# A change to a kernel

A Trainium2 kernel in raw Bass. Each change is traced through the code before it is run; then its result is given, and at the end why.

## The inputs

From the reference program:

~~~python
D_MODEL = 1024
BATCH = 1
SEQ = 256
DEPTH = 2
A_HEADS = 4
A_HEAD_DIM = 128
D_A = A_HEADS * A_HEAD_DIM
CHUNK = 128
B_GROUPS = 4
D_B = D_MODEL - D_A
B_CONV = 3
D_IN_AB = 2 * D_A + 3 * D_B
D_RNN = D_MODEL
LRU_HEADS = 8
LRU_HEAD_DIM = D_RNN // LRU_HEADS
C_CONV = 4
LRU_C = 8.0
N_GROUPS = 4
EXPERTS_PER_GROUP = 8
N_EXPERTS = N_GROUPS * EXPERTS_PER_GROUP
TOP_K = 2
D_EXPERT = 512
MOE_BLOCK = 128
N_EVEN = (DEPTH + 1) // 2
N_ODD = DEPTH // 2
EPS = 1e-6
POOL_WINDOWS = (2, 4, 8, 16)
POOL_GROUPS = len(POOL_WINDOWS)
POOL_GROUP_DIM = D_MODEL // 8
POOL_DIM = POOL_GROUPS * POOL_GROUP_DIM
POOL_WMAX = max(POOL_WINDOWS)
HEAD_DIM = 64
N_Q_HEADS = D_MODEL // 128
N_KV_HEADS = 2
GQA_GROUP = N_Q_HEADS // N_KV_HEADS
ATTN_DIM = N_Q_HEADS * HEAD_DIM
KV_DIM = N_KV_HEADS * HEAD_DIM
WINDOW = 128
BLOCK = 128
ROPE_THETA = 500000.0
ROT_DIM = HEAD_DIM // 4
N_BRANCHES = 2
IN_DIM = POOL_DIM + ATTN_DIM + 2 * KV_DIM + N_BRANCHES * D_MODEL
D_FF = 2816
def setup_inputs(seed=0):
    out = dict(first_inputs(seed))
    for name, value in second_inputs(seed + 1).items():
        if name != "x":
            out[name + "_2"] = value
    return out
def setup_inputs(seed=0):
    import zlib
    import numpy as np
    out = dict(_drawn_inputs(seed))
    spreads = {}
    factors = {'c_b_a': 8.0,
     'c_b_x': 5.849,
     'moe_b_rg': 4.089,
     'q_norm_2': 8.0,
     'k_norm_2': 8.0,
     'sinks_2': 46.118}
    for name, (base, spread) in spreads.items():
        noise = np.random.default_rng([zlib.crc32(name.encode()), seed]).standard_normal(out[name].shape)
        drawn = base * np.exp(spread * noise) if base else spread * noise
        out[name] = __import__('jax').numpy.asarray(drawn.astype(out[name].dtype))
    for name, factor in factors.items():
        out[name] = (out[name] * factor).astype(out[name].dtype)
    return out
~~~

## The kernel

This version passes the check below. Parts that the changes do not touch are left out, as marked.

~~~python
import numpy as np
import concourse.bass as bass
from concourse import mybir
from concourse.alu_op_type import AluOpType as ALU
F32 = mybir.dt.float32
I32 = mybir.dt.int32
BF16 = mybir.dt.bfloat16
F32R = mybir.dt.float32r
ACTF = mybir.ActivationFunctionType
X = mybir.AxisListType.X
P = 128
D = 1024
KD = D // P
T = 256
# ... lines 15 to 18 left out
N_GROUPS, PER_GROUP = 4, 8
N_EXP = N_GROUPS * PER_GROUP
D_EXP = 512
FE = D_EXP // P
CAP = 32
QUAD = P // CAP
QUADS = N_EXP // QUAD
D_FF = 2816
GF = 2
N_GRP = D_FF // P // GF
# ... lines 29 to 37 left out
CHUNK = 256
RING_F = KD * CHUNK
EXP_F = KD * D_EXP
WORK_F = 8912
SCRATCH_F = 10080
def constant_table():
    i = np.arange(P)
    parts = [("ident", np.eye(P)), ("ones", np.ones((P, P))), ("mean", np.full((P, P), 1.0 / D))]
# ... lines 46 to 48 left out
    parts.append(("iota", np.tile(np.arange(CAP, dtype=np.float64), (P, 1))))
    parts.append(("rank", np.tile(PER_GROUP - np.arange(PER_GROUP), (P, 1))))
# ... lines 51 to 56 left out
    parts.append(("rcount", np.tile(cnt.reshape(1, -1), (P, 1))))
# ... lines 58 to 60 left out
    where, at = {}, 0
    for name, v in parts:
        where[name] = (at, v.shape[1])
        at += v.shape[1]
    return where, np.concatenate([v for _, v in parts], axis=1).astype(np.float32)
def small_layout():
    cols = [("norm_mix_g", 2 * KD), ("norm_ffn_g", 2 * KD), ("norm_final_g", KD),
# ... lines 68 to 72 left out
    where, at = {}, 0
    for name, n in cols:
        where[name] = (at, n)
        at += n
    return where, at
def dense_chunks():
    def cols(n, l, c0, w=CHUNK):
# ... lines 80 to 119 left out
    def up(self, *event):
        self.n += self.step
        self.at[event] = self.n
        return self.sem
# ... lines 124 to 128 left out
    def wait_ge(self, signal, *event):
        value = signal.value(event)
        if self.seen.get(signal.name, 0) < value:
            self.seen[signal.name] = value
            self.e.wait_ge(signal.sem, value)
def build(nc, a, out, known):
    G, V, S, TE = nc.gpsimd, nc.vector, nc.scalar, nc.tensor
    PE, ACT, DVE, POOL, SP = (Waiting(e) for e in (nc.tensor, nc.scalar, nc.vector, nc.gpsimd, nc.sync))
    mm = nc.tensor.matmul
# ... lines 138 to 142 left out
    products = signal("products")
    rounded = signal("rounded")
    acted = signal("acted")
    remainder = signal("remainder")
    vec = signal("vec")
# ... lines 148 to 154 left out
    tail_loaded = [[signal(f"tail{x}{f}_loaded", 16) for f in range(4)] for x in range(2)]
# ... lines 156 to 158 left out
    cw, _ = constant_table()
# ... lines 160 to 168 left out
    def k_view(ap, n):
        return ap.rearrange("p (k n) -> p k n", n=n)
    consts, _ = place("consts", n_const)
    small, _ = place("small", n_small)
    xflat, _ = place("xT", KD * T)
# ... lines 174 to 176 left out
    rinv, _ = place("rinv", T + 8)
    root_inverse, rinv, of_token = rinv, rinv[:, 0:T], rinv[:, T:T + TT]
    both = [place(n, KD)[0] for n in ("gain_both", "gain_squared")]
    most_tokens, _ = place("most_tokens", 2, I32)
    zeros, _ = place("zeros", 256, F32)
    zeros = nc.alloc_sbuf_tensor_at("zeros16", [P, 512], BF16, offset=_)[:, :]
    probe, _ = place("probe", 1)
    n_route = KD * (N_GROUPS + N_EXP)
    routers, _ = place("routers", 2 * n_route)
# ... lines 186 to 197 left out
    h_both, _ = place("h_both", 2 * KD * T, F32R, lent_at + 16 * RING_F)
# ... lines 199 to 202 left out
    scratch, _ = place("scratch", SCRATCH_F, F32, ring3_at + 16 * GF * T)
    ps = nc.alloc_psum_tensor("ps", [P, 8, 512], F32)
    bank = [ps[:, b, :] for b in range(8)]
    again_done = {(l, tag): (nc.alloc_semaphore(f"pe_{tag}{l}"), nc.alloc_semaphore(f"act_{tag}{l}"),
                             nc.alloc_semaphore(f"dve_{tag}{l}"),
                             [nc.alloc_semaphore(f"matrix{s}_{tag}{l}") for s in range(RING)],
# ... lines 209 to 234 left out
    y_slots = wk(D)
    silu_g, hid, hidT = ([wk(2 * P) for _ in range(2)] for _ in range(3))
    pick, pick_g, spread = wk(TT * P), wk(TT * P), wk(T)
# ... lines 238 to 297 left out
    for key in halved:
# ... lines 299 to 301 left out
    FIRST = {"ab": ("ab", 0), "lru": ("lru", 0), "f10": ("f10", "g", 0)}
    AS_LOADED = [key for key, _, split in chunks
                 if key in [*FIRST.values()] + [("lru", 8 + c) for c in range(4)] and not split]
# ... lines 305 to 307 left out
        return key[1] in ("d", "wp", "wa") or key[0] in AS_COLUMNS and key[1] in (0, 1)
    def tile_of(ap, key, f):
        if by_rows(key):
            return ap[:, f * D:(f + 1) * D]
        return k_view(ap, CHUNK)[:, :, f * P:(f + 1) * P]
    def half_of(key, f, j):
        ap = w_halves[halves_of[key]][j][:, f * D:(f + 1) * D]
        return ap if by_rows(key) else k_view(ap, P)
# ... lines 316 to 321 left out
    before = dict(zip(STAGES, ["in"] + STAGES))
# ... lines 323 to 335 left out
    hT_free = {"lru": (products, "gather", 0, QUADS - 1, 1),
               "f10": (products, "gather", 1, QUADS - 1, 1)}
    def x_event(s, q):
# ... lines 339 to 341 left out
        return (vec, "mx", int(p[3]), QUADS - 1, q) if p.startswith("moe") else (vec, "x", p, q)
# ... lines 343 to 347 left out
        DVE.seen[vec.name] = vec.n
# ... lines 349 to 353 left out
    whole_h = view(work, 0, KD)
# ... lines 355 to 357 left out
    N_MATRIX = 2 * QUADS * RING
    LAST_PAIR = 2 * QUADS - 1
    def places(l):
# ... lines 361 to 371 left out
        last, after = {}, []
        for n, where in enumerate(taken):
            after.append(last.get(where))
            last[where] = n
        return taken, after, last
    PLACES = [places(l) for l in range(2)]
    def matrix_event(l, pr, s):
        ring, i = PLACES[l][0][pr * RING + s]
        at = {"a": 0, "b": 3, "x": 6, "w": 9}[ring] + i
        return (expert_ring + extra + further_places)[at], (matrix_loaded + extra_loaded + further_loaded)[at]
    FURTHER = [expert_ring[0:3] + expert_ring[4:6] + [extra[EXTRA[l][1][0] // 2]] for l in range(2)]
    def read_by(l, n):
        pr, s = divmod(n, RING)
# ... lines 385 to 390 stand in the diff
    def pe_program(_):
        emptied = [()] * 8
        def claim(b, *by):
            if emptied[b]:
                PE.wait_ge(*emptied[b])
            emptied[b] = by
        def keep_awake(n, b):
            if emptied[b]:
                PE.wait_ge(*emptied[b])
            for _ in range(n):
                mm(bank[b], zeros[:, 0:P], zeros[:, :], start=True, stop=True)
        def triple(o, w, x, start, stop, **kw):
            mm(o, w[0], x[0], start=start, stop=False, **kw)
            mm(o, w[0], x[1], start=False, stop=False, **kw)
            return mm(o, w[1], x[0], start=False, stop=stop, **kw)
        def square_mean(s, b):
            claim(b, acted, "rms", s)
            PE.wait_ge(vec, "ss", s)
            mm(bank[b][:, 0:T], C("mean"), square_sum[:, 0:T], start=True, stop=False)
            ins = mm(bank[b][:, 0:T], C("mean"), square_sum[:, T:2 * T], start=False, stop=True)
            if s in AS_COLUMNS:
                for tt in range(TT):
                    for j in range(2):
                        ins = mm(bank[b][:, T + tt:T + tt + 1], square_sum[:, j * T + tt * P:j * T + (tt + 1) * P],
                                 C("mean")[:, 0:1], start=j == 0, stop=j == 1)
            if s == "f10":
                PE.wait_ge(vec, "final_sum")
                ins = mm(bank[b][:, T:2 * T], C("mean"), final_sum, start=True, stop=True)
            ins.then_inc(products.up("ms", s), 1)
        def tile_products(key, b, ready, x=h_halves, ks=range(KD), between=None):
            w = weights(key)
            for f in range(2):
# ... lines 423 to 425 left out
                for n, k in enumerate(ks):
                    PE.wait_ge(*ready(k))
# ... lines 428 to 430 left out
        def rows_in_steps(key, b, ready, steps, x=h_halves, said=None):
            w = weights(key)
            PE.wait_ge(remainder, key, 1)
            for ks in steps:
                for f in range(2):
                    for k in ks:
                        PE.wait_ge(*ready(k))
                        ins = triple(bank[b][:, f * T:(f + 1) * T], [v[:, f, k, :] for v in w], [v[:, k, :] for v in x],
                                     f == k == 0, False, skip_group_check=True)
# ... lines 440 to 443 left out
        def split_products(key, b, s, between=None):
            w = weights(key)
            for f in range(2):
# ... lines 447 to 449 left out
                for k in range(KD):
                    PE.wait_ge(remainder, "h", s, k)
                    mm(bank[b + f], w[0][:, f, k, :], h_pairs[:, k, :], start=k == 0, stop=False)
                PE.wait_ge(remainder, key, f)
                for k in range(KD):
                    ins = mm(bank[b + f][:, 0:T], w[1][:, f, k, :], h_halves[0][:, k, :], start=False, stop=k == KD - 1)
                ins.then_inc(products.up(key, f), 1)
        def split_by_rows(key, b, s):
            w = weights(key)
            for ks in (range(6), range(6, KD)):
                for f in range(2):
                    PE.wait_ge(rounded, key, f)
                    for k in ks:
                        PE.wait_ge(remainder, "h", s, k)
                        mm(bank[b + f], w[0][:, f, k, :], h_pairs[:, k, :], start=k == 0, stop=False, skip_group_check=True)
            for f in range(2):
                PE.wait_ge(remainder, key, f)
                for k in range(KD):
                    ins = mm(bank[b + f][:, 0:T], w[1][:, f, k, :], h_halves[0][:, k, :], start=False, stop=k == KD - 1,
                             skip_group_check=True)
# ... lines 470 to 492 left out
        def project(s, first, ready, ks=range(KD), x=h_halves, steps=((0, 1, 2, 3, 4, 5), (6, 7))):
# ... lines 494 to 529 left out
        def sums_of_tokens(s, q):
            if q == 2:
                for tt in range(TT):
                    claim(5 * tt, acted, "rms", s, tt)
# ... lines 534 to 536 left out
            x = k_view(square_sum, T) if q == 2 else pair(squares_of_moe, 3)
            for tt in range(TT):
                for j in range(2):
                    ins = mm(bank[5 * tt][:, 0:1], x[:, j, tt * P:(tt + 1) * P], C("mean")[:, 0:1],
# ... lines 541 to 543 left out
        def ab():
            PE.wait_ge(vec, "zeros")
            keep_awake(16, 7)
            claim(1, acted, "v", 0)
            claim(2, acted, "v", 1)
# ... lines 549 to 553 left out
            for j, b in enumerate((3, 4, 5, 6, 7, 1, 3, 4)):
                claim(b, vec, *out_of[j])
# ... lines 556 to 559 left out
                if j == 1:
                    PE.wait_ge(vec, "ws", NA - 1)
                    claim(2, acted, "wsT")
# ... lines 563 to 565 left out
                if j == 6:
                    PE.wait_ge(vec, "ln", 1)
                    claim(0, vec, "ya", 1)
                    claim(2, vec, "ya", 3)
                    for h in range(NA):
                        for c in range(TT):
                            ins = mm(bank[h // 2 * 2][:, (h % 2) * T + c * P:(h % 2) * T + (c + 1) * P],
# ... lines 573 to 575 left out
        def lru():
            wa, wx = (k_view(slot(("lru", n))[:, 0:KD * P], P) for n in ("c_w_a", "c_w_x"))
            def gates(g):
                for m in range(2):
                    b = GATE_BANK[g % 2][m]
                    claim(b, acted, "tanh", g, m)
                    for f in range(2):
                        h = 2 * g + f
                        PE.wait_ge(vec, "xr", h)
                        ins = mm(bank[b][:, f * T:(f + 1) * T], (wa, wx)[m][:, h, :], lru_xr[:, h, :], start=True, stop=True)
                    ins.then_inc(products.up("gate", g, m), 1)
            for j, b in enumerate((0, 1, 2, 0)):
                claim(b, vec, "xr_in", j)
                if j:
                    tile_products(("lru", j), b, h_of("lru"))
                else:
                    first_products("lru", b)
# ... lines 593 to 596 left out
            for j in range(4):
# ... lines 598 to 601 left out
                claim(4 + j, vec, "scaled_gate", j)
                tile_products(("lru", 4 + j), 4 + j, h_of("lru"), between=(lambda: gates(2)) if j == 1 else None)
            project("lru", 8, lambda k: (remainder, "gy", k // 2))
        def whole_by_rows(s, first, ready, x):
            for q in range(3):
                for j in range(2):
                    key = (s, first + j)
                    w = k_view(slot(key), CHUNK)
                    PE.wait_ge(dense_loaded[place_of[key]], *key)
                    for k in ((0, 1, 2, 3), (4, 5), (6, 7))[q]:
                        PE.wait_ge(*ready(k))
                        for f in range(2):
                            ins = mm(bank[1 + j][:, f * T:(f + 1) * T], w[:, k, f * P:(f + 1) * P], x[:, k, :],
# ... lines 615 to 630 stand in the diff
                PE.wait_ge(acted, "whole", "ab", k)
                if k < 2:
                    PE.wait_ge(first_loaded)
                else:
                    PE.wait_ge(dense_loaded[place_of[key]], *key)
                for tt in range(TT):
                    ins = mm(bank[b + tt], whole_h[:, k, tt * P:(tt + 1) * P], w[:, k, :], start=k == 0, stop=False)
            ins.then_inc(products.up(key, 1), 1)
        def moe(l):
            s = f"moe{l}"
            for b in range(4):
                claim(1 + b, acted, "h_tok", l, b)
# ... lines 643 to 649 left out
            claim(7, vec, "ranked", l)
            b7 = bank[7]
            mm(b7[:, 0:N_EXP], C("before"), chosen[:, 0, :], start=True, stop=True)
            mm(b7[:, N_EXP:2 * N_EXP], C("ones"), chosen[:, 0, :], start=True, stop=False)
            mm(b7[:, N_EXP:2 * N_EXP], C("before"), chosen[:, 1, :], start=False, stop=True)
            mm(b7[:, 2 * N_EXP:3 * N_EXP], C("ones"), chosen[:, 0, :], start=True, stop=False)
            mm(b7[:, 2 * N_EXP:3 * N_EXP], C("ones"), chosen[:, 1, :], start=False, stop=True).then_inc(
                products.up("ranked", l), 1)
            PE.wait_ge(acted, "h_tok", l, 3)
            for qd in range(QUADS):
                if qd == QUADS - 1:
# ... lines 661 to 665 left out
        def gather(b):
            for k in range(4 * b, 4 * b + 4):
                for tt in range(TT):
                    ins = mm(bank[b][:, (k % 4) * P:(k % 4 + 1) * P], h_tok[:, tt * D + k * P:tt * D + (k + 1) * P],
                             pick[:, tt * P:(tt + 1) * P], start=tt == 0, stop=tt == TT - 1)
            return ins
        def gate_up(pr, m, matrix, ks=range(KD)):
            half = D_EXP // 2
            for k in ks:
                for x in range(2):
                    w = k_view(matrix[x], D_EXP)
                    for hf in range(2):
                        c = (2 * x + hf) * CAP
                        ins = mm(bank[2 + pr][c:c + CAP, m * half:(m + 1) * half],
# ... lines 680 to 694 stand in the diff
                ins = TE.transpose(bank[b][:, q * P:(q + 1) * P], src[:, q * P:(q + 1) * P], C("ident"))
            return ins
        def combine(b, q):
            for j in range(2):
                ins = mm(bank[b][:, j * T:(j + 1) * T], y_slots[:, (2 * q + j) * P:(2 * q + j + 1) * P], spread,
                         start=True, stop=True)
            return ins
        def quad(l, qd):
            PE.wait_ge(vec, "pick", l, qd)
            claim(0, acted, "xs", l, qd)
            gather(0).then_inc(products.up("gather", l, qd, 0), 1)
            claim(1, vec, "xs", l, qd)
            gather(1).then_inc(products.up("gather", l, qd, 1), 1)
            claim(5, acted, "spread", l, qd)
# ... lines 709 to 712 left out
            for pr in range(2):
                claim(2 + pr, vec, "hid", l, qd, pr)
                for m in range(2):
                    if 2 * qd + pr == LAST_PAIR and m == 1:
                        last_up(l, pr)
                        continue
                    matrix = []
                    for x in range(2):
                        where, event = matrix_event(l, 2 * qd + pr, 2 * m + x)
                        PE.wait_ge(event, l, 2 * qd + pr, 2 * m + x)
                        matrix.append(where)
                    if 2 * qd + pr + m == 0:
                        gate_up(pr, m, matrix, range(KD // 2)).then_inc(products.up("gu", l, 0, 0, "half"), 1)
                        gate_up(pr, m, matrix, range(KD // 2, KD)).then_inc(products.up("gu", l, 0, 0), 1)
                        continue
                    gate_up(pr, m, matrix).then_inc(products.up("gu", l, 2 * qd + pr, m), 1)
                PE.wait_ge(vec, "hid", l, qd, pr)
                claim(4, vec, "hidT", l, qd, pr)
# ... lines 731 to 747 stand in the diff
                if q == 2:
                    PE.wait_ge(vec, "y", l, qd)
                claim(b, vec, "mx", l, qd, q)
                combine(b, q).then_inc(products.up("comb", l, qd, q), 1)
        def last_up(l, pr):
            matrix = [matrix_event(l, LAST_PAIR, 2 + x) for x in range(2)]
            for i in range(2):
                for x in range(2):
                    PE.wait_ge(up_loaded[x][i], l)
# ... lines 757 to 771 stand in the diff
                further(l, "more", 1)
                with TE.If(most > 2 * CAP):
                    further(l, "rest", T // CAP - 2)
        def further(l, tag, passes):
            fp, fa, fv, fm, _ = again_done[l, tag]
            with TE.Fori(0, passes) as p:
                with TE.Fori(0, QUADS) as g:
                    it = p * QUADS + g
                    TE.wait_ge(fv, it * 14 + 4)
                    gather(0).then_inc(fp, 1)
# ... lines 782 to 785 left out
                    for pr in range(2):
# ... lines 787 to 793 left out
                        down_pair(pr, FURTHER[l][4:6]).then_inc(fp, 1)
                    TE.wait_ge(fa, it * 5 + 5)
                    TE.wait_ge(fv, it * 14 + 10)
                    for q, b in enumerate((5, 0, 1, 4)):
                        ins = combine(b, q)
                    ins.then_inc(fp, 1)
                    TE.wait_ge(fv, it * 14 + 14)
        def ffn(s):
            def gate_up_of(g):
                mean_in = ("g", 1) if s == "f10" else None
                for kind, b in GLU_BANK.items():
                    key = (s, kind[0], g)
                    for f in range(2):
                        claim(b + f, *((acted, "part") if key in AS_LOADED else (vec, "joined")), s, kind, g)
                    if key in AS_LOADED:
                        first_products(s, b)
                    else:
                        if (kind, g) == ("gate", 0):
                            split_by_rows(key, b, s)
                            continue
# ... lines 814 to 816 left out
            def down(g):
# ... lines 818 to 820 left out
                last = g == N_GRP - 1
                steps = [(f, k) for f in range(GF) for k in range(KD)]
                if last:
                    steps = [(f, k) for q in range(4) for f in range(GF) for k in (2 * q, 2 * q + 1)]
                    PE.wait_ge(remainder, key, 1)
                for n, (f, k) in enumerate(steps):
                    PE.wait_ge(remainder, key, f)
                    ins = triple(bank[4 + k // 2][:, (k % 2) * T:(k % 2 + 1) * T], [v[:, f, k, :] for v in w],
                                 [h[:, f * T:(f + 1) * T] for h in x], g == f == k % 2 == 0, False, skip_group_check=True)
                    if last and n % 4 == 3:
                        ins.then_inc(products.up(key, "q", n // 4), 1)
                    elif not last and k == KD - 1:
                        ins.then_inc(products.up(key, f), 1)
            gate_up_of(0)
            for g in range(1, N_GRP):
                gate_up_of(g)
                if g == 1:
                    for q in range(4):
                        claim(4 + q, vec, "x", s, q)
                down(g - 1)
            down(N_GRP - 1)
        def mix(l):
            s = f"m{l}"
            for j in range(13):
                b = 1 + j if j < 3 else 6 + j % 2
                if j < 2:
                    if j == 0:
                        claim(1, acted, "qkv", s, 0)
                        claim(2, acted, "qkv", s, 1)
# ... lines 850 to 852 left out
                elif j == 2:
                    claim(b, acted, "qkv", s, j)
# ... lines 855 to 946 left out
        if by_rows(key) and key[1] in (0, 1) or key[0][0] == "m" and key[1] == 2:
# ... lines 948 to 950 left out
        if key[1] in ("wp", "wa"):
            return "branch", key[0], int(key[1] == "wa"), 2 * key[2] + 1
        return key, f
    def act_program(_):
# ... lines 955 to 960 left out
        def hi(key, halves=(0, 1)):
            ACT.wait_ge(dense_loaded[place_of[key]], *key)
            for f in halves:
                if held_before[key]:
                    ACT.wait_ge(products, *used(held_before[key], f))
                if key[0] in ("lru", "f10"):
                    where = ("b", halves_of[key]) if halves_of[key] < 2 else ("w", 1)
                    ACT.wait_ge(products, *last_of(0 if key[0] == "lru" else 1, *where))
                S.copy(half_of(key, f, 0), tile_of(slot(key), key, f)).then_inc(rounded.up(key, f), 1)
# ... lines 970 to 986 left out
        def whole(s, ks=range(KD)):
            for k in ks:
# ... lines 989 to 991 left out
                S.activation(whole_h[:, k, :], xT[:, k, :], ACTF.Copy, scale=GAIN[s][:, k:k + 1]).then_inc(
# ... lines 993 to 1004 left out
        def ab():
# ... lines 1006 to 1026 left out
            S.copy(wsT.rearrange("p h t -> p (h t)"), bank[2]).then_inc(acted.up("wsT"), 1)
# ... lines 1028 to 1038 left out
            for q in (0, 2, 1, 3):
                ACT.wait_ge(products, ("ab", 9), *(("rows", q) if q < 3 else (1,)))
                ACT.wait_ge(vec, *(("yb", q - 2) if q > 1 else ("ya", 2 * q + 1)))
                S.copy(pair(h_halves[0], q), pair(ab_y, q)).then_inc(rounded.up("y", q), 1)
# ... lines 1043 to 1054 left out
        def lru():
# ... lines 1056 to 1108 left out
            for g in range(4):
                ACT.wait_ge(vec, "gy", g)
                ACT.wait_ge(products, ("lru", 7), 1)
                S.copy(pair(h_halves[0], g), pair(lru_gate, g)).then_inc(rounded.up("gy", g), 1)
            project("lru", 8, [("lru", 10), ("lru", 11)])
        def moe(l):
# ... lines 1115 to 1133 left out
            for qd in range(QUADS):
                if qd == QUADS - 1:
# ... lines 1136 to 1142 left out
        def quad(l, qd):
            ACT.wait_ge(products, "gather", l, qd, 0)
            if qd:
                ACT.wait_ge(products, "gu", l, 2 * qd - 1, 1)
            S.copy(xs[:, 0:4, :].rearrange("p k c -> p (k c)"), bank[0]).then_inc(acted.up("xs", l, qd), 1)
            ACT.wait_ge(products, "pickT", l, qd)
            if qd:
                ACT.wait_ge(products, "comb", l, qd - 1, 3)
            S.copy(spread, bank[5][:, 0:T]).then_inc(acted.up("spread", l, qd), 1)
            for pr in range(2):
                ACT.wait_ge(products, "gu", l, 2 * qd + pr, 1)
# ... lines 1154 to 1162 stand in the diff
                S.wait_ge(vec.sem, vec.value(("mx", l, QUADS - 2, 3)))
                further(l, "more", 1)
                with S.If(most > 2 * CAP):
                    further(l, "rest", T // CAP - 2)
        def further(l, tag, passes):
            fp, fa, fv, _, _ = again_done[l, tag]
            with S.Fori(0, passes) as p:
                with S.Fori(0, QUADS) as g:
                    it = p * QUADS + g
                    S.wait_ge(fp, it * 10 + 1)
                    S.copy(xs[:, 0:4, :].rearrange("p k c -> p (k c)"), bank[0]).then_inc(fa, 1)
                    S.wait_ge(fp, it * 10 + 3)
                    S.copy(spread, bank[5][:, 0:T]).then_inc(fa, 1)
# ... lines 1176 to 1179 left out
                    S.copy(y_slots[:, 0:512], bank[6]).then_inc(fa, 1)
                    S.wait_ge(fv, it * 14 + 14)
        def ffn(s):
            if s == "f10":
                whole(s)
# ... lines 1185 to 1189 left out
            def part(kind, n):
                b = GLU_BANK[kind]
                ACT.wait_ge(products, (s, kind[0], n), 1)
                if (s, kind, n) == ("f10", "gate", 0):
                    ins = S.copy(silu_f[0], bank[b])
                else:
                    if n > (s == "f10" and kind == "gate"):
                        ACT.wait_ge(vec, "joined", s, kind, n - 1)
                    ins = S.copy(two(part_f[kind]), ps[:, b:b + 2, T:2 * T])
# ... lines 1199 to 1202 left out
            def hid_hi(n):
# ... lines 1204 to 1206 left out
                S.copy(hid_halves[n % 2][0], hid_f[n % 2]).then_inc(rounded.up("hid", s, n), 1)
            last = N_GRP - 1
# ... lines 1209 to 1218 left out
            for n in range(1, N_GRP):
# ... lines 1220 to 1222 left out
                hi((s, "d", n) if n == last else (s, "g", n + 1))
                silu(n)
                part("up", n)
                if n < last:
# ... lines 1227 to 1263 left out
        def mix(l):
# ... lines 1265 to 1305 left out
            for b in (0, 2, 4):
                ACT.wait_ge(products, "pT", s, b)
                S.copy(pT[:, 4 * b * P:4 * (b + 1) * P], bank[PT_BANK[b]]).then_inc(acted.up("pT", s, b), 1)
            hi((s, "wa", 0))
            for q in range(2):
                ACT.wait_ge(products, "oT", s)
                S.copy(oT[0][:, 2 * q:2 * q + 2, :], two(bank[4 + q])).then_inc(rounded.up("oT", s, q), 1)
            hi((s, "wa", 1))
            hi((s, 13))
            for q in range(4):
# ... lines 1316 to 1318 left out
                S.copy(pair(y_halves[0], q), pair(merged, q)).then_inc(rounded.up("merged", s, q), 1)
# ... lines 1320 to 1329 left out
    def dve_program(_):
        def lo(key, halves=(0, 1)):
# ... lines 1332 to 1569 left out
        def route(l):
# ... lines 1571 to 1585 left out
            for tt in range(TT):
                ins = V.tensor_tensor(k_view(chosen[:, tt, :], PER_GROUP), k_view(rest_of[:, tt, of_groups], PER_GROUP),
# ... lines 1588 to 1595 left out
            seq(V.scalar_tensor_tensor(posm, k_view(bank[7][:, 0:TT * N_EXP], N_EXP), 1.0, chosen, ALU.add, ALU.mult))
            seq(V.tensor_scalar(posm, posm, -1.0, None, ALU.add))
        def weigh(l):
# ... lines 1599 to 1607 left out
            seq(V.tensor_tensor(first, first, bc(col_of[5], N_EXP), ALU.mult))
            seq(V.tensor_tensor(second, second, bc(col_of[4], N_EXP), ALU.mult))
            seq(V.tensor_tensor(first, first, second, ALU.add))
            seq(V.tensor_tensor(gates, first, chosen, ALU.mult), "gates", l)
        def count(l):
            V.tensor_reduce(col_of[6][:, 0], bank[7][:, 2 * N_EXP:3 * N_EXP], X, ALU.max).then_inc(vec.up("ranked", l), 1)
            DVE.wait_ge(vec, "ranked", l)
            seq(V.tensor_copy(most_tokens[:, l:l + 1], col_of[6][:, 0]), "flag", l)
        def moe(l):
            route(l)
            for qd in range(QUADS):
                if qd == QUADS - 1:
# ... lines 1620 to 1626 left out
        def picks(es, tt):
            iota = C("iota").unsqueeze(1).to_broadcast([P, QUAD, CAP])
            slot_of = posm[:, tt, es].unsqueeze(2).to_broadcast([P, QUAD, CAP])
            return V.tensor_tensor(k_view(pick[:, tt * P:(tt + 1) * P], CAP), slot_of, iota, ALU.is_equal)
        def picks_of_gates(es, tt):
            gate_of = gates[:, tt, es].unsqueeze(2).to_broadcast([P, QUAD, CAP])
            return V.tensor_tensor(k_view(pick_g[:, tt * P:(tt + 1) * P], CAP), k_view(pick[:, tt * P:(tt + 1) * P], CAP),
# ... lines 1634 to 1639 left out
        def quad(l, qd):
            if qd:
                DVE.wait_ge(products, "pickT", l, qd - 1)
            es = slice(qd * QUAD, (qd + 1) * QUAD)
# ... lines 1644 to 1653 left out
            DVE.wait_ge(products, "gather", l, qd, 1)
            if qd:
                DVE.wait_ge(products, "gu", l, 2 * qd - 1, 1)
            V.tensor_copy(xs[:, 4:8, :].rearrange("p k c -> p (k c)"), bank[1]).then_inc(vec.up("xs", l, qd), 1)
            for pr in range(2):
                DVE.wait_ge(acted, "silu", l, qd, pr)
                if qd:
                    DVE.wait_ge(products, "hidT", l, qd - 1, pr)
                hid_of(pr).then_inc(vec.up("hid", l, qd, pr), 1)
                DVE.wait_ge(products, "hidT", l, qd, pr)
# ... lines 1664 to 1674 stand in the diff
                add_quad(b, q).then_inc(vec.up("mx", l, qd, q), 1)
        def again(l, most):
            with V.If(most > CAP):
                V.wait_ge(vec.sem, vec.value(("mx", l, QUADS - 2, 3)))
                further(l, "more", 1)
                with V.If(most > 2 * CAP):
                    further(l, "rest", T // CAP - 2)
                    places_back(l, "rest", T // CAP - 2)
                places_back(l, "more", 1)
        def places_back(l, tag, passes):
            shift = again_done[l, tag][4]
            V.tensor_scalar(posm, posm, float(passes * CAP), None, ALU.add).then_inc(shift, 1)
            V.wait_ge(shift, passes + 1)
        def further(l, tag, passes):
            fp, fa, fv, _, shift = again_done[l, tag]
            with V.Fori(0, passes) as p:
                V.tensor_scalar(posm, posm, -float(CAP), None, ALU.add).then_inc(shift, 1)
                V.wait_ge(shift, p + 1)
                V.sem_inc(turns, 1)
                with V.Fori(0, QUADS) as g:
                    it = p * QUADS + g
# ... lines 1696 to 1703 left out
                    for pr in range(2):
# ... lines 1705 to 1707 left out
                        V.tensor_copy(hidT[pr], bank[4][:, 0:2 * P]).then_inc(fv, 1)
                    V.wait_ge(fp, it * 10 + 9)
                    V.tensor_copy(y_slots[:, 512:1024], bank[7]).then_inc(fv, 1)
                    V.wait_ge(fp, it * 10 + 10)
                    for q, b in enumerate((5, 0, 1, 4)):
# ... lines 1713 to 1737 left out
        def ffn(s):
# ... lines 1739 to 1767 left out
            last = N_GRP - 1
# ... lines 1769 to 1840 left out
        def softmax(s, blk):
            l = int(s[1])
            nm, mx, sk, sm = (stat[:, 8 * i:8 * i + 8] for i in range(4))
# ... lines 1844 to 1978 left out
    def sp_program(_):
# ... lines 1980 to 1982 left out
        def first_load():
            half = 2 * CHUNK * KD // 4
            load(dense_ring[0][:, 0:half], a["dense"][0][:, 0:half], first_loaded)
            dense_loaded[0].n += 16
            sync.dma_start(dense_ring[0][:, half:], a["dense"][0][:, half:]).then_inc(dense_loaded[0].sem, 16)
# ... lines 1988 to 2007 left out
        def matrix(l, pr, s):
            dst, event = matrix_event(l, pr, s)
            sync.dma_start(dst, matrix_source(l, pr, s)).then_inc(event.up(l, pr, s), 16)
        def piece(l, n, i, parts, said_by=None):
# ... lines 2012 to 2016 left out
        def experts(l, first, last):
            for n in range(first, last):
                old = PLACES[l][1][n]
                if old == 0:
                    for i in range(2):
                        SP.wait_ge(products, "gu", l, 0, 0, *(() if i else ("half",)))
# ... lines 2023 to 2047 left out
        def again(l, most):
            with sync.If(most > CAP):
                sync.wait_ge(vec.sem, vec.value(("mx", l, QUADS - 2, 3)))
# ... lines 2051 to 2053 left out
        def further(l, tag, passes):
            fp, fa, fv, fm, _ = again_done[l, tag]
# ... lines 2056 to 2058 left out
            with sync.Fori(0, passes) as p:
                with sync.Fori(0, QUADS) as g:
                    it = p * QUADS + g
# ... lines 2062 to 2071 left out
        for i in range(2):
            c = slice(i * KD * T // 2, (i + 1) * KD * T // 2)
# ... lines 2074 to 2085 left out
        for l in range(2):
            last = order.index(("ab", 13) if l == 0 else ("lru", 11)) + 1
            for i, n in enumerate(range(done, last)):
# ... lines 2089 to 2093 left out
            done = last
            n = 4
            for i, both in enumerate(EXTRA[l]):
                for d in both:
                    old = [k for k in order[:last] if place_of[k] == d][-1]
# ... lines 2099 to 2119 left out
        for q in range(4):
            SP.wait_ge(vec, "x", "f21", q)
            c = slice(q * 2 * T, (q + 1) * 2 * T)
# ... lines 2123 to 2131 left out
WEIGHTS = ["moe_w_gate", "moe_w_up", "moe_w_down"]
def lay_out(inputs):
    f = lambda n: np.asarray(inputs[n])
    col = lambda v: np.moveaxis(v.reshape(*v.shape[:-1], v.shape[-1] // P, P), -1, 0).reshape(P, -1)
    row = lambda v: np.broadcast_to(v.reshape(1, -1), (P, v.size))
    parts = [col(f(n)) for n in ("norm_mix_g", "norm_ffn_g", "norm_final_g", "b_conv_w", "c_conv_w", "c_conv_b",
                                 "c_b_a", "c_b_x", "c_lambda", "ln_ffn1_2", "ln_mix_2", "ln_ffn2_2", "pool_scale_2",
                                 "a_ln_g")]
    of_tiles = lambda v: v.reshape(-1, P, v.shape[1]).swapaxes(0, 1).reshape(P, -1)
    moe_b = np.concatenate([f("moe_b_rg"), f("moe_b_re")], axis=1)
    parts += [row(v) for v in (f("a_ws_b"), moe_b, f("q_norm_2"), f("k_norm_2"), f("sinks_2"))]
    small = np.ascontiguousarray(np.concatenate(parts, axis=1))
# ... lines 2144 to 2151 stand in the diff
    chunks = dense_chunks()
    dense = np.zeros((len(chunks), P, RING_F), np.float32)
    for i, (_, layout, _) in enumerate(chunks):
        v = layout(lambda n, l: f(n)[l])
        dense[i, :, :v.shape[1]] = v
    arrays["dense"] = dense
    return {n: np.ascontiguousarray(v) for n, v in arrays.items()}
def make(arrays, new_core):
    values = {}
    for _ in range(2):
        nc = new_core()
        aps = {n: nc.dram_tensor("in_" + n, v.shape, mybir.dt.from_np(v.dtype), kind="ExternalInput").ap()
               for n, v in arrays.items()}
# ... lines 2165 to 2167 left out
def kernel(**inputs):
    import concourse.bacc as bacc
    from concourse.bass_utils import run_bass_kernel_spmd
    arrays = lay_out(inputs)
    nc = make(arrays, lambda: bacc.Bacc("TRN2", target_bir_lowering=False, num_devices=1, dynamic_dma_scratch_size=128))
    r = run_bass_kernel_spmd(nc, [{"in_" + n: v for n, v in arrays.items()}], core_ids=[0])
    return r.results[0]["out"].reshape(P, KD, T).transpose(2, 1, 0).reshape(1, T, D)
~~~

## The check

Each version is built for the chip and then run in the instruction-level simulator with its race detector on. The run must end, and the outputs must be finite and agree with the reference within bounds. A version can fail by a data race, a semaphore race, a deadlock, NaN or inf, wrong values, a read of memory that it has not written, or a refusal by the build. The simulator fills memory that was never written with NaN and refuses most reads of bytes that still belong to an earlier tile.

## Change 1, to the kernel above

~~~diff
--- before.py
+++ after.py
@@ -385,6 +385,7 @@
         return ("gu", l, pr, s // 2) if s < 4 else ("down", l, pr)
     def last_of(l, *where):
         return read_by(l, PLACES[l][2][where])
+    LAST_Y_BANK, LAST_MX_BANK = (6, 7, 0, 1), (5, 4, 2, 3)
     PT_BANK = (0, 1, 4, 5, 6, 7)
     BRANCH_BANK = ((2, 3, 0, 1), (4, 5, 6, 7))
     GATE_BANK = ((1, 3), (2, 0))
@@ -615,16 +616,18 @@
                                      start=k == f == 0, stop=False, skip_group_check=True)
                             if k == KD - 1:
                                 ins.then_inc(products.up(key, f), 1)
-        def as_loaded(key, b, ready, x):
+        def first_products(s, b):
+            key = FIRST[s]
             w = k_view(slot(key), CHUNK)
             PE.wait_ge(dense_loaded[place_of[key]], *key)
-            for f in range(2):
-                for k in range(KD):
-                    PE.wait_ge(*ready(k))
-                    ins = mm(bank[b][:, f * T:(f + 1) * T], w[:, k, f * P:(f + 1) * P], x[:, k, :], start=k == 0, stop=k == KD - 1)
-                ins.then_inc(products.up(key, f), 1)
-        def first_products(s, b):
-            as_loaded(FIRST[s], b, lambda k: (acted, "whole", s, k), whole_h)
+            for ks in (range(6), range(6, KD)):
+                for f in range(2):
+                    for k in ks:
+                        PE.wait_ge(acted, "whole", s, k)
+                        ins = mm(bank[b][:, f * T:(f + 1) * T], w[:, k, f * P:(f + 1) * P], whole_h[:, k, :], start=k == f == 0,
+                                 stop=False, skip_group_check=True)
+                    if k == KD - 1:
+                        ins.then_inc(products.up(key, f), 1)
         def first_token_products(key, b):
             w = k_view(slot(key), 2 * CHUNK)
             for k in range(KD // 2):
@@ -680,15 +683,17 @@
                                  xs[:, k, (2 * pr + x) * CAP:(2 * pr + x + 1) * CAP],
                                  w[:, k, hf * half:(hf + 1) * half], start=k == 0, stop=k == KD - 1)
             return ins
-        def down_pair(pr, matrix, fs=range(FE), ns=range(2)):
-            for n in ns:
-                for f in fs:
-                    for x in range(2):
-                        w = k_view(matrix[x], D)
-                        c = (f % 2) * P + x * 2 * CAP + (f // 2) * CAP
-                        r0 = (2 * pr + x) * CAP
-                        ins = mm(bank[6 + n][r0:r0 + CAP, :], hidT[pr][:, c:c + CAP],
-                                 w[:, f, n * 512:(n + 1) * 512], start=f == 0, stop=f == FE - 1)
+        def down_columns(pr, matrix, b, cols, parts):
+            for f in range(FE):
+                for x in range(2):
+                    w = matrix[x].rearrange("p (q f n) -> p q f n", f=FE, n=CHUNK)
+                    c = (f % 2) * P + x * 2 * CAP + (f // 2) * CAP
+                    r0 = (2 * pr + x) * CAP
+                    ins = mm(bank[b][r0:r0 + CAP, cols], hidT[pr][:, c:c + CAP], w[:, parts, f, :], start=f == 0, stop=f == FE - 1)
+            return ins
+        def down_pair(pr, matrix):
+            for n in range(2):
+                ins = down_columns(pr, matrix, 6 + n, slice(0, 512), slice(2 * n, 2 * n + 2))
             return ins
         def transposes(b, src):
             for q in range(2):
@@ -731,17 +736,26 @@
                 transposes(4, hid[pr]).then_inc(products.up("hidT", l, qd, pr), 1)
                 PE.wait_ge(vec, "hidT", l, qd, pr)
                 if pr == 0:
-                    claim(6, acted, "y", l, qd)
-                    claim(7, vec, "y", l, qd)
+                    if qd == QUADS - 1:
+                        for q in range(4):
+                            claim(LAST_Y_BANK[q], acted, "y", l, qd, q)
+                    else:
+                        claim(6, acted, "y", l, qd)
+                        claim(7, vec, "y", l, qd)
                 if 2 * qd + pr == LAST_PAIR:
                     last_down(l, pr)
-                    continue
+                    return
                 matrix = []
                 for x in range(2):
                     where, event = matrix_event(l, 2 * qd + pr, 4 + x)
                     PE.wait_ge(event, l, 2 * qd + pr, 4 + x)
                     matrix.append(where)
-                down_pair(pr, matrix).then_inc(products.up("down", l, 2 * qd + pr), 1)
+                if qd == QUADS - 1:
+                    for q in range(4):
+                        ins = down_columns(pr, matrix, LAST_Y_BANK[q], slice(0, CHUNK), q)
+                else:
+                    ins = down_pair(pr, matrix)
+                ins.then_inc(products.up("down", l, 2 * qd + pr), 1)
             PE.wait_ge(acted, "y", l, qd)
             PE.wait_ge(acted, "spread", l, qd)
             for q, b in enumerate((5, 0, 1, 4)):
@@ -757,15 +771,21 @@
                 ins = gate_up(pr, 1, [where for where, _ in matrix], range(i * KD // 2, (i + 1) * KD // 2))
             ins.then_inc(products.up("gu", l, LAST_PAIR, 1), 1)
         def last_down(l, pr):
-            matrix = [matrix_event(l, LAST_PAIR, 4 + x) for x in range(2)]
-            for f in range(FE):
+            matrix = [matrix_event(l, LAST_PAIR, 4 + x)[0] for x in range(2)]
+            for i in range(4):
                 for x in range(2):
-                    PE.wait_ge(tail_loaded[x][f], l)
-                if f < FE - 1:
-                    down_pair(pr, [where for where, _ in matrix], [f])
-            for n in range(2):
-                down_pair(pr, [where for where, _ in matrix], [FE - 1], [n]).then_inc(
-                    products.up("down", l, LAST_PAIR, *(("half",) if n == 0 else ())), 1)
+                    PE.wait_ge(tail_loaded[x][i], l)
+                down_columns(pr, matrix, LAST_Y_BANK[i], slice(0, CHUNK), i).then_inc(
+                    products.up("down", l, LAST_PAIR, *((i,) if i < 3 else ())), 1)
+                if i:
+                    last_combine(l, i - 1)
+            last_combine(l, 3)
+        def last_combine(l, q):
+            b = LAST_MX_BANK[q]
+            PE.wait_ge(acted, "y", l, QUADS - 1, q)
+            PE.wait_ge(acted, "spread", l, QUADS - 1)
+            claim(b, vec, "mx", l, QUADS - 1, q)
+            combine(b, q).then_inc(products.up("comb", l, QUADS - 1, q), 1)
         def again(l, most):
             with TE.If(most > CAP):
                 TE.wait_ge(vec.sem, vec.value(("mx", l, QUADS - 2, 3)))
@@ -1154,9 +1174,15 @@
                 if qd:
                     ACT.wait_ge(vec, "hid", l, qd - 1, pr)
                 silu_of(pr).then_inc(acted.up("silu", l, qd, pr), 1)
-            ACT.wait_ge(products, "down", l, 2 * qd + 1, *(("half",) if qd == QUADS - 1 else ()))
             if qd:
                 ACT.wait_ge(products, "comb", l, qd - 1, 3)
+            if qd == QUADS - 1:
+                for q in range(4):
+                    ACT.wait_ge(products, "down", l, LAST_PAIR, *((q,) if q < 3 else ()))
+                    S.copy(y_slots[:, q * CHUNK:(q + 1) * CHUNK],
+                           bank[LAST_Y_BANK[q]][:, 0:CHUNK]).then_inc(acted.up("y", l, qd, q), 1)
+                return
+            ACT.wait_ge(products, "down", l, 2 * qd + 1)
             S.copy(y_slots[:, 0:512], bank[6]).then_inc(acted.up("y", l, qd), 1)
         def again(l, most):
             with S.If(most > CAP):
@@ -1664,11 +1690,12 @@
                 if qd:
                     DVE.wait_ge(products, "down", l, 2 * (qd - 1) + pr)
                 V.tensor_copy(hidT[pr], bank[4][:, 0:2 * P]).then_inc(vec.up("hidT", l, qd, pr), 1)
-            DVE.wait_ge(products, "down", l, 2 * qd + 1)
-            if qd:
-                DVE.wait_ge(products, "comb", l, qd - 1, 3)
-            V.tensor_copy(y_slots[:, 512:1024], bank[7]).then_inc(vec.up("y", l, qd), 1)
-            for q, b in enumerate((5, 0, 1, 4)):
+            if qd < QUADS - 1:
+                DVE.wait_ge(products, "down", l, 2 * qd + 1)
+                if qd:
+                    DVE.wait_ge(products, "comb", l, qd - 1, 3)
+                V.tensor_copy(y_slots[:, 512:1024], bank[7]).then_inc(vec.up("y", l, qd), 1)
+            for q, b in enumerate(LAST_MX_BANK if qd == QUADS - 1 else (5, 0, 1, 4)):
                 DVE.wait_ge(products, "comb", l, qd, q)
                 if qd:
                     DVE.wait_ge(vec, "mx", l, qd - 1, q)
@@ -2144,8 +2171,11 @@
     arrays = {"x": of_tiles(f("x").reshape(T, D).T), "consts": constant_table()[1], "small": small}
     for n in WEIGHTS:
         v = f(n)
-        v = v.reshape(2 * N_EXP, -1, P, v.shape[-1]).swapaxes(1, 2).reshape(2 * N_EXP, P, EXP_F)
-        arrays[n] = v
+        if n == "moe_w_down":
+            v = v.reshape(2 * N_EXP, FE, P, 4, CHUNK).transpose(0, 2, 3, 1, 4)
+        else:
+            v = v.reshape(2 * N_EXP, -1, P, v.shape[-1]).swapaxes(1, 2)
+        arrays[n] = v.reshape(2 * N_EXP, P, EXP_F)
     arrays["a_ws"] = f("a_ws")[0].swapaxes(0, 1).reshape(P, -1)
     arrays["routers"] = np.concatenate([of_tiles(np.concatenate([f("moe_w_rg")[l], f("moe_w_re")[l]], axis=1))
                                         for l in range(2)], axis=1)
~~~

### Trace

1. The hunks in order.
- New constants `LAST_Y_BANK = (6, 7, 0, 1)` and `LAST_MX_BANK = (5, 4, 2, 3)`.
- `first_products` absorbs `as_loaded`: k runs 0..5 then 6..7, both f halves open in one bank, `start=k == f == 0`.
- `down_columns` reads the down matrix as `p q f n` (4, 4, 256); `down_pair` calls it for banks 6 and 7.
- PE `quad`, qd = 7: claims on banks 6, 7, 0, 1; pair 0 writes 256 columns of each; `return` after `last_down`.
- `last_down` goes by column quarter, events `("down", l, 15, i)`; new `last_combine`.
- ACT `quad`, qd = 7: four copies into `y_slots`, events `("y", l, 7, q)`.
- DVE `quad`, qd = 7: the copy of `bank[7]` is dropped; `add_quad` reads `LAST_MX_BANK`.
- `lay_out`: new order for `moe_w_down`.

2. `first_products` flags. Does the half f = 1, with no start, add onto stale data? The matmul k = 0, f = 0 writes all 128 partitions with start. The Trainium skill, "PSUM — Partial Sum Buffer", states that this clears the written-bits of the whole bank on those quadrants, that a matmul without the flag overwrites where the bit is clear, and that the last flag has no effect. Columns 256..511 at k = 0, f = 1 therefore overwrite, k = 1..5 add, and the round k = 6, 7 adds on both halves. The page warns of a second start in an open bank; none is issued here. The increment fires only when `k == KD - 1`, so `(key, 0)` and `(key, 1)` each come once, in the old order. `(key, 0)` is now followed by two matmuls into the same bank where it was eight. The printed readers wait on `(s, kind[0], n), 1`; the lru reader is left out. The printed diff removes the only shown call of `as_loaded`.

3. Layout. `moe_w_down[e]` is [512, 1024]. The reshape gives (e, f, p, q, n) with row f·128+p and column q·256+n; the transpose gives (e, p, q, f, n), 4·4·256 = 4096 = `EXP_F`. This equals `"p (q f n) -> p q f n"`. For `down_pair` with n = 1, `w[:, 2:4, f, :]` is [128, 2, 256], columns 512..1023 in order, step 1024 inside the partition, output 512 columns of bank 7. That is one bank, with partitions from dim 0 only. For integer `parts` the operand is [128, 256] against 256 output columns. `further` reaches the matrix through `down_pair`, so it sees the same view.

4. Down flags. r0 = (2·pr+x)·32 takes 0, 32 for pair 0 and 64, 96 for pair 1. Each x owns a quadrant, so `start=f == 0` clears only its own bits. Pair 1's starts in `last_down` leave the rows 0..63 from pair 0 intact in banks 6, 7, 0, 1.

5. Tail loads. `tail_loaded[x][i]` used to release f = i, elements i·1024..(i+1)·1024 of the flat matrix. In the new layout the same range is q = i with all four f, which is what `down_columns(..., i)` reads after the same wait. The body of `piece` is left out; the printed ranges coincide.

6. Banks 0 and 1 as down targets. In quad 7 they were claimed by `(acted, "xs", l, 7)` and `(vec, "xs", l, 7)`; the new claims wait for exactly those. Banks 6 and 7 wait for `(acted, "y", l, 6)` and `(vec, "y", l, 6)`, both still raised since 6 < `QUADS - 1`. The `again` block, by lines 659-660, 1134-1135 and 1618-1619, sits in the qd = 7 turn and waits for `("mx", l, 6, 3)`; it ends on PE with `fv ≥ it*14+14`, after its readers of banks 5, 0, 1, 4.

7. ACT copies against PE writes. Copy q reads `bank[LAST_Y_BANK[q]][:, 0:256]` after `("down", l, 15, q)`. The Trainium skill, "TensorE: Matmul & The Clock Gate", states that matmuls end in program order, so pair 0's rows are complete too and all 128 partitions are written. Can PE write a bank during its copy? PE order: down into 6; down into 7, combine into 5; down into 0, combine into 4; down into 1, combine into 2; combine into 3. No bank is written again after its down event. The overwrite of `y_slots` follows `("comb", l, 6, 3)`, a wait kept above the branch, which also covers columns 512..1023 that DVE used to guard with it.

8. `last_combine(q)` reads `y_slots` columns 2q·128..(2q+2)·128, that is q·256..(q+1)·256, after `("y", l, 7, q)`, and `spread` after its event. Claims: bank 5 waits `spread`; bank 4 waits `(vec, "hidT", l, 7, 1)`; banks 2 and 3 wait `(vec, "hid", l, 7, pr)`. Is ACT's silu read of banks 2, 3 covered? DVE's `hid_of` follows `DVE.wait_ge(acted, "silu", l, qd, pr)`, so yes. `combine` writes columns 0..511 with start and stop; `add_quad(b, q)` reads the same bank by the same index and still waits `("mx", l, 6, q)`.

9. Removed events and cycles. `("down", l, 15, "half")` had ACT as its printed waiter, now changed. `(vec, "y", l, 7)` and `(acted, "y", l, 7)` were awaited in PE's tail, skipped by `return`, and by the claims on 6 and 7, now renamed. Plain `("down", l, 15)` is still raised at i = 3, after every read of the matrices, so `read_by` holds. DVE loses its wait on `("down", l, 15)`; `("comb", l, 7, 2)` comes later on PE. Chain: down i → ACT copy i → combine i, and PE issues down i+1 before awaiting copy i. ACT awaits in rising order; nothing waits backwards.

10. The next stage. The last `mx` readers now hold 5, 4, 2, 3 and ACT holds 6, 7, 0, 1; `emptied` records both. In `ffn`, `first_products` is preceded by `claim(b + f, ...)`, in `lru` by `claim(b, vec, "xr_in", j)`. `keep_awake` and `square_mean` also consult `emptied`. A write without a claim would matter for banks 2 and 3, read by DVE until `("mx", l, 7, 3)`; every printed first write claims, and the stage entries are left out.

11. Weighing. No printed line gives a fault. The riskiest new access is `combine` into banks 2 and 3 and their reuse after the layer; `claim(b, vec, "mx", l, QUADS - 1, q)` in `last_combine` closes both directions. Next come the tail pieces under the new layout, whose ranges match, and the strided moving operand, which is legal by its shape. The remaining risk is a race or refusal from omitted lines. The version is expected to pass.

Verdict before the run: it passes the check (chance of passing: 82 in 100).

### Result

The version passed the check. It also gave the right result on a Trainium2 chip.

## Why change 1 passed

A near version failed with a data race:

~~~text
PsumBankConflict: PSUM bank conflict (core 0): Activation READ(ps) and the earlier PE WRITE(ps) both use PSUM bank 6, partitions 64-95, and nothing orders them: the earlier instruction is PE instruction #2210 and engine Activation is only synchronized with PE instructions through #2203.
Prior Instruction I-3064 :  PE Matmult out=[dt.float32@ps_set+265472:[[4096, 32], [1, 256]]] in=[dt.float32@dense_ring_62_set+1792:[[12288, 128], [1, 256]], dt.float32@work_53_set+7584:[[8912, 128], [1, 32]]] start_tensor_calc=False stop_tensor_calc=True tile_size=(128, 32) tile_position=(0, 64) 
[cut]
~~~

From that version to this one:

~~~diff
--- before.py
+++ after.py
@@ -386,4 +386,5 @@
     def last_of(l, *where):
         return read_by(l, PLACES[l][2][where])
+    LAST_Y_BANK, LAST_MX_BANK = (6, 7, 0, 1), (5, 4, 2, 3)
     PT_BANK = (0, 1, 4, 5, 6, 7)
     BRANCH_BANK = ((2, 3, 0, 1), (4, 5, 6, 7))
@@ -736,7 +737,10 @@
                 PE.wait_ge(vec, "hidT", l, qd, pr)
                 if pr == 0:
-                    last = qd == QUADS - 1
-                    claim(6, acted, "y", l, qd, *((1,) if last else ()))
-                    claim(7, *((acted, "y", l, qd, 3) if last else (vec, "y", l, qd)))
+                    if qd == QUADS - 1:
+                        for q in range(4):
+                            claim(LAST_Y_BANK[q], acted, "y", l, qd, q)
+                    else:
+                        claim(6, acted, "y", l, qd)
+                        claim(7, vec, "y", l, qd)
                 if 2 * qd + pr == LAST_PAIR:
                     last_down(l, pr)
@@ -747,5 +751,10 @@
                     PE.wait_ge(event, l, 2 * qd + pr, 4 + x)
                     matrix.append(where)
-                down_pair(pr, matrix).then_inc(products.up("down", l, 2 * qd + pr), 1)
+                if qd == QUADS - 1:
+                    for q in range(4):
+                        ins = down_columns(pr, matrix, LAST_Y_BANK[q], slice(0, CHUNK), q)
+                else:
+                    ins = down_pair(pr, matrix)
+                ins.then_inc(products.up("down", l, 2 * qd + pr), 1)
             PE.wait_ge(acted, "y", l, qd)
             PE.wait_ge(acted, "spread", l, qd)
@@ -767,5 +776,5 @@
                 for x in range(2):
                     PE.wait_ge(tail_loaded[x][i], l)
-                down_columns(pr, matrix, 6 + i // 2, slice(i % 2 * CHUNK, (i % 2 + 1) * CHUNK), i).then_inc(
+                down_columns(pr, matrix, LAST_Y_BANK[i], slice(0, CHUNK), i).then_inc(
                     products.up("down", l, LAST_PAIR, *((i,) if i < 3 else ())), 1)
                 if i:
@@ -773,5 +782,5 @@
             last_combine(l, 3)
         def last_combine(l, q):
-            b = (5, 0, 1, 4)[q]
+            b = LAST_MX_BANK[q]
             PE.wait_ge(acted, "y", l, QUADS - 1, q)
             PE.wait_ge(acted, "spread", l, QUADS - 1)
@@ -1172,5 +1181,5 @@
                     ACT.wait_ge(products, "down", l, LAST_PAIR, *((q,) if q < 3 else ()))
                     S.copy(y_slots[:, q * CHUNK:(q + 1) * CHUNK],
-                           bank[6 + q // 2][:, q % 2 * CHUNK:(q % 2 + 1) * CHUNK]).then_inc(acted.up("y", l, qd, q), 1)
+                           bank[LAST_Y_BANK[q]][:, 0:CHUNK]).then_inc(acted.up("y", l, qd, q), 1)
                 return
             ACT.wait_ge(products, "down", l, 2 * qd + 1)
@@ -1687,5 +1696,5 @@
                     DVE.wait_ge(products, "comb", l, qd - 1, 3)
                 V.tensor_copy(y_slots[:, 512:1024], bank[7]).then_inc(vec.up("y", l, qd), 1)
-            for q, b in enumerate((5, 0, 1, 4)):
+            for q, b in enumerate(LAST_MX_BANK if qd == QUADS - 1 else (5, 0, 1, 4)):
                 DVE.wait_ge(products, "comb", l, qd, q)
                 if qd:
~~~

The weak place is the last quad, where `last_down` now works by column quarter and ACT copies quarter q while PE is already writing quarter q+1. PE issues the `down_columns` call for i+1 with no wait on copy i.

The rule comes from the Trainium skill, "PSUM — Partial Sum Buffer", and from the message: two engines on one bank × 32-partition quadrant collide even at disjoint columns, so the guard goes by bank, not address.

The near version put the quarters at `6 + i // 2`, so quarters 0 and 1 shared bank 6. The message names a PE write of 32 partitions × 256 columns at `tile_position=(0, 64)`, #2210, while ACT is synchronized only through #2203. One call issues 4 × 2 = 8 matmuls. The last for x = 0 (r0 = 64, `stop_tensor_calc=True`) is the seventh, and 2203 + 7 = 2210. The output offset 265472 = 64 × 4096 + 6 × 512 + 256 is partition 64, bank 6, column 256, which is quarter 1's write. The copy of quarter 1 waits for that write, so the read is the copy of quarter 0. By that page the chip raises a collision error where the two accesses overlap in time (not run).

`LAST_Y_BANK = (6, 7, 0, 1)` gives each quarter its own bank, which PE does not write while the copy is pending. That takes banks 0 and 1 from `combine`, so `LAST_MX_BANK = (5, 4, 2, 3)` moves it, guarded by `claim(b, vec, "mx", l, QUADS - 1, q)`.

The trace in hindsight. Step 7 decided it by listing PE's bank order and showing that each down bank is left alone during its copy, the point at which the near version failed. Step 11 ranked `combine` into banks 2 and 3 as riskiest instead, which no failing run points to.

Steps 2, 5, 6 and 10 rested on left-out lines: the lru reader, the body of `piece`, the position of `again`, and the stage entries. The pass and the right result on the chip settle the tail pieces under the new layout, the single start in `first_products`, and the [128, 2, 256] moving operand.

To carry over. When a matmul output is split into pieces so that another engine evacuates one piece while PE writes the next, list the bank and quadrant of each piece. Disjoint columns of one bank do not separate them; each piece needs its own bank, its own quadrants or a wait.
